# A change to a kernel

A Trainium2 kernel in Tile. Each change is traced through the code before it is run; then its result is given, and at the end why.

## The inputs

From the reference program:

~~~python
D_MODEL = 1024
BATCH = 1
SEQ = 256
DEPTH = 2
D_PLE = 256
D_POOL = 512
D_CONV = D_MODEL - D_POOL
POOL_WINDOWS = (2, 4, 8, 16)
N_POOL_GROUPS = len(POOL_WINDOWS)
POOL_GROUP_DIM = D_POOL // N_POOL_GROUPS
CONV_WIDTH = 31
D_IN_PROJ = D_POOL + 2 * D_CONV
D_FF_DENSE = 2816
N_EXPERTS = 8
TOP_K = 2
D_FF_EXPERT = 3584
N_DENSE = (DEPTH + 1) // 2
N_MOE = DEPTH // 2
DEEPNORM_ALPHA = (2.0 * DEPTH) ** 0.25
DEEPNORM_BETA = (8.0 * DEPTH) ** -0.25
LN_EPS = 1e-5
kernel_name = "hybrid_pool_conformer_moe_deepnorm"
_drawn_inputs = setup_inputs
def setup_inputs(seed: int = 0) -> dict:
    key = jax.random.key(seed)
    ks = iter(jax.random.split(key, 32))
    f32 = jnp.float32
    def nrm(shape, scale):
        return jax.random.normal(next(ks), shape, f32) * scale
    def gain(shape):
        return 1.0 + nrm(shape, 0.02)
    L = DEPTH
    return {
        "x": nrm((BATCH, SEQ, D_MODEL), 1.0),
        "p": nrm((DEPTH, BATCH, SEQ, D_PLE), 1.0),
        "w_in": nrm((L, D_MODEL, D_IN_PROJ), D_MODEL ** -0.5),
        "pool_w": nrm((L, N_POOL_GROUPS, POOL_GROUP_DIM, POOL_GROUP_DIM), POOL_GROUP_DIM ** -0.5),
        "pool_scale": gain((L, D_POOL)),
        "conv_w": nrm((L, CONV_WIDTH, D_CONV), CONV_WIDTH ** -0.5),
        "conv_b": nrm((L, D_CONV), 0.02),
        "conv_ln_g": gain((L, D_CONV)),
        "conv_ln_b": nrm((L, D_CONV), 0.02),
        "conv_pw": nrm((L, D_CONV, D_CONV), D_CONV ** -0.5),
        "w_out": nrm((L, D_MODEL, D_MODEL), DEEPNORM_BETA * D_MODEL ** -0.5),
        "ln1_g": gain((L, D_MODEL)),
        "ln1_b": nrm((L, D_MODEL), 0.02),
        "dense_w1": nrm((N_DENSE, D_MODEL, D_FF_DENSE), D_MODEL ** -0.5),
        "dense_w3": nrm((N_DENSE, D_MODEL, D_FF_DENSE), D_MODEL ** -0.5),
        "dense_w2": nrm((N_DENSE, D_FF_DENSE, D_MODEL), DEEPNORM_BETA * D_FF_DENSE ** -0.5),
        "router_w": nrm((N_MOE, D_MODEL, N_EXPERTS), D_MODEL ** -0.5),
        "exp_w1": nrm((N_MOE, N_EXPERTS, D_MODEL, D_FF_EXPERT), D_MODEL ** -0.5),
        "exp_w3": nrm((N_MOE, N_EXPERTS, D_MODEL, D_FF_EXPERT), D_MODEL ** -0.5),
        "exp_w2": nrm((N_MOE, N_EXPERTS, D_FF_EXPERT, D_MODEL), DEEPNORM_BETA * D_FF_EXPERT ** -0.5),
        "ln2_g": gain((L, D_MODEL)),
        "ln2_b": nrm((L, D_MODEL), 0.02),
        "ple_gate_w": nrm((L, D_MODEL, D_MODEL), D_MODEL ** -0.5),
        "ple_w": nrm((L, D_PLE, D_MODEL), DEEPNORM_BETA * D_PLE ** -0.5),
    }
def setup_inputs(seed=0):
    import zlib
    import numpy as np
    out = dict(_drawn_inputs(seed))
    spreads = {}
    factors = {'pool_scale': 7.327, 'conv_b': 5.899, 'conv_ln_g': 7.109, 'conv_ln_b': 8.0}
    for name, (base, spread) in spreads.items():
        noise = np.random.default_rng([zlib.crc32(name.encode()), seed]).standard_normal(out[name].shape)
        drawn = base * np.exp(spread * noise) if base else spread * noise
        out[name] = __import__('jax').numpy.asarray(drawn.astype(out[name].dtype))
    for name, factor in factors.items():
        out[name] = (out[name] * factor).astype(out[name].dtype)
    return out
~~~

## The kernel

This version passes the check below. Parts that the changes do not touch are left out, as marked.

~~~python
from contextlib import ExitStack
import numpy as np
import concourse.bass as bass
import concourse.tile as tile
from concourse import mybir
from concourse._compat import with_exitstack
F32 = mybir.dt.float32
F32R = mybir.dt.float32r
I32 = mybir.dt.int32
AF = mybir.ActivationFunctionType
ALU = mybir.AluOpType
AX = mybir.AxisListType
PSUM = bass.MemoryType.PSUM
P = 128
D = 1024
S = 256
L = 2
KD = D // P
NPOOL = 512
NCONV = 512
TAPS = 31
NG = 4
POOL_WINDOWS = (2, 4, 8, 16)
DFF = 2816
DFE = 3584
NE = 8
FE = DFE // 512
ALPHA = (2.0 * L) ** 0.25
# ... lines 29 to 105 stand in the diff
        return pacc.tile([P, 512], F32, tag="acc", name=name)
    def mmt(name):
# ... lines 108 to 133 stand in the diff
        else:
            units = [(f"e{e}_{c}", a["exp_w1"][e, c], a["exp_w3"][e, c], a["exp_w2"][e, c], 512)
                     for e in range(NE) for c in range(FE)]
        for i, (tag, w1, w3, w2, nf) in enumerate(units):
            up_items(tag, w1, w3, nf)
            if i:
                down_items(units[i - 1][0], units[i - 1][3], units[i - 1][4])
# ... lines 141 to 207 stand in the diff
            nc.vector.bn_stats(st[:, i], s_)
        mv = sm.tile([P, 2], F32, tag="mv", name="mv")
        nc.vector.bn_aggr(mv, st[:, :len(srcs)].rearrange("p a b -> p (a b)"))
        ve = sm.tile([P, 1], F32, tag="ve", name="ve")
        nc.vector.tensor_scalar_add(ve, mv[:, 1:2], EPS)
        rs = sm.tile([P, 1], F32, tag="rs", name="rs")
# ... lines 214 to 224 stand in the diff
            cs = [x[h][:, c * 512:(c + 1) * 512] for c in range(2)]
            if psums is not None:
                for c in range(2):
                    nc.vector.scalar_tensor_tensor(cs[c], cs[c], ALPHA, psums[h][c], op0=ALU.mult, op1=ALU.add)
            mu, rs = norm_scalars(cs)
            for c in range(2):
                s_ = slice(c * 512, (c + 1) * 512)
# ... lines 232 to 328 stand in the diff
        return s_
    def glu(s_, p3, nf, h, gate=None):
        g = tl(f"g{h}", [512])
        if gate is None:
            nc.vector.tensor_mul(g[:, :nf], p3[:, :nf], s_[:, :nf])
        else:
            nc.vector.scalar_tensor_tensor(g[:, :nf], p3[:, :nf], gate, s_[:, :nf], op0=ALU.mult, op1=ALU.mult)
# ... lines 336 to 379 stand in the diff
            nc.vector.tensor_copy(cc[:, h, 1:2], gate[:, h, bass.ds(e, 1)])
            nc.vector.tensor_scalar(sel[:, h], iota, cc[:, h, 0:1], None, op0=ALU.is_equal)
# ... lines 382 to 388 stand in the diff
            nc.tensor.matmul(ps[:, 0:1], sel[:, h], cc[:, h, 1:2], start=h == 0, stop=h == 1)
        gsl = tl(f"gsl{par}", [1])
        nc.vector.tensor_copy(gsl, ps[:, 0:1])
        return sel, selT, gsl
    def gather(sel, xr, par):
        xg = Split(tl(f"xH{par}", [KD, P], F32R), tl(f"xL{par}", [KD, P], F32R))
        for b in range(2):
            t = mmt("ps_xg")
            for i in range(4):
                k = b * 4 + i
                for h in range(2):
                    nc.tensor.matmul(t[:, i * P:(i + 1) * P], xr[h][:, k * P:(k + 1) * P], sel[:, h],
                                     start=h == 0, stop=h == 1)
# ... lines 402 to 410 stand in the diff
                nc.tensor.matmul(ps, selT[:, h], y.h[:, c], start=True, stop=False)
                nc.tensor.matmul(ps, selT[:, h], y.l[:, c], start=False, stop=True)
                yo = yacc[h][:, c * 512:(c + 1) * 512]
                nc.vector.tensor_add(yo, yo, ps)
# ... lines 415 to 452 stand in the diff
        gate = tl("gate", [2, NE])
        posm = tl("posm", [2, NE])
# ... lines 455 to 461 stand in the diff
                                 start=k == 0, stop=k == KD - 1)
                if not k:
                    nc.tensor.matmul(ps[:, :NE], xl, wrs[:, k, 0], start=False, stop=False)
            nc.vector.tensor_copy(lg[:, h], ps[:, NE:2 * NE])
            nc.vector.tensor_add(lg[:, h], lg[:, h], ps[:, :NE])
            lh = lg[:, h]
            rows = lh[:, :, None].to_broadcast([P, NE, NE])
            cols = lh[:, None, :].to_broadcast([P, NE, NE])
            gt = sm.tile([P, NE, NE], F32, tag="gt", name="gt")
            eq = sm.tile([P, NE, NE], F32, tag="eq", name="eq")
            nc.vector.tensor_tensor(gt, cols, rows, op=ALU.is_gt)
            nc.vector.tensor_tensor(eq, cols, rows, op=ALU.is_equal)
            nc.vector.tensor_mul(eq, eq, tie)
            nc.vector.tensor_add(gt, gt, eq)
            rank = sm.tile([P, NE], F32, tag="rank", name="rank")
            nc.vector.tensor_reduce(rank, gt, axis=AX.X, op=ALU.add)
            nc.vector.tensor_scalar(msk[:, h], rank, 2.0, None, op0=ALU.is_lt)
            mx = sm.tile([P, 8], F32, tag="mx", name="mx")
            nc.vector.max(mx, lh)
            df = sm.tile([P, 2], F32, tag="df", name="df")
            nc.vector.tensor_sub(df[:, 0:1], mx[:, 0:1], mx[:, 1:2])
            nc.vector.tensor_sub(df[:, 1:2], mx[:, 1:2], mx[:, 0:1])
            gp = sm.tile([P, 2], F32, tag="gp", name="gp")
            nc.scalar.activation(gp, df, AF.Sigmoid)
            o1 = sm.tile([P, NE], F32, tag="o1", name="o1")
            nc.vector.tensor_scalar(o1, rank, 0.0, gp[:, 0:1], op0=ALU.is_equal, op1=ALU.mult)
            nc.vector.tensor_scalar(gate[:, h], rank, 1.0, gp[:, 1:2], op0=ALU.is_equal, op1=ALU.mult)
            nc.vector.tensor_add(gate[:, h], gate[:, h], o1)
        ps = mmt("ps_pos")
        nc.tensor.matmul(ps[:, 0:NE], ltri, msk[:, 0], start=True, stop=True)
        nc.tensor.matmul(ps[:, NE:2 * NE], ones, msk[:, 0], start=True, stop=False, skip_group_check=True)
        nc.tensor.matmul(ps[:, NE:2 * NE], ltri, msk[:, 1], start=False, stop=True, skip_group_check=True)
        nc.tensor.matmul(ps[:, 2 * NE:3 * NE], ones, msk[:, 0], start=True, stop=False, skip_group_check=True)
        nc.tensor.matmul(ps[:, 2 * NE:3 * NE], ones, msk[:, 1], start=False, stop=True, skip_group_check=True)
        off = sm.tile([P, 2, NE], F32, tag="off", name="off")
        nc.vector.tensor_scalar(off, msk, -512.0, 512.0, op0=ALU.mult, op1=ALU.add)
        nc.vector.tensor_add(posm.rearrange("p h e -> p (h e)"), off.rearrange("p h e -> p (h e)"), ps[:, 0:2 * NE])
        cmax = sm.tile([P, 1], F32, tag="cmax", name="cmax")
# ... lines 500 to 506 stand in the diff
        cnt = nc.values_load(ci[0:1, 0:1], min_val=0, max_val=S)
# ... lines 508 to 513 stand in the diff
            xg = gather(sel, xr, e % 2)
            accs = [acc("y") for _ in range(2)]
# ... lines 516 to 525 stand in the diff
                prev = (e, c, accs, selT, hidden(g, 512, par))
        finish(*prev, yacc)
        xT2 = new_xT()
# ... lines 529 to 586 stand in the diff
def rows(w, r):
    K, N = w.shape
    return np.ascontiguousarray(w.reshape(K // r, r // P, P, N).transpose(0, 2, 1, 3)).reshape(K // r, P, (r // P) * N)
def part(v):
    v = v.reshape(*v.shape[:-1], v.shape[-1] // P, P)
# ... lines 592 to 607 stand in the diff
    for l in range(L):
        vec[:, l, V_CW:V_CW + 124] = part(i["conv_w"][l]).transpose(0, 2, 1).reshape(P, 124)
        for at, name in ((V_CB, "conv_b"), (V_PS, "pool_scale")):
            vec[:, l, at:at + 4] = part(i[name][l])
    o["vec"] = vec
    for name in ("ln1_g", "ln1_b", "ln2_g", "ln2_b", "conv_ln_g", "conv_ln_b"):
        o[name] = i[name]
    nch = ND
    for name in ("dense_w1", "dense_w3"):
        w = np.zeros((nch, P, 4096), np.float32)
        for c, (f0, nf) in enumerate(DENSE_CHUNKS):
            w[c, :, :KD * nf] = cols(i[name][0][:, f0:f0 + nf], nf)[0]
        o[name] = w
    w = np.zeros((nch, P, 4096), np.float32)
    for c, (f0, nf) in enumerate(DENSE_CHUNKS):
        w[c, :, :nf // P * D] = rows(i["dense_w2"][0][f0:f0 + nf], nf)[0]
    o["dense_w2"] = w
    o["router"] = i["router_w"][0].reshape(KD, P, NE).transpose(1, 0, 2)
    for name in ("exp_w1", "exp_w3"):
        o[name] = np.stack([cols(i[name][0, e], 512) for e in range(NE)])
    o["exp_w2"] = np.stack([rows(i["exp_w2"][0, e], 512) for e in range(NE)])
    return o
def kernel(**inputs):
    import concourse.bacc as bacc
    from concourse.bass_utils import run_bass_kernel_spmd
    nc = bacc.Bacc("TRN2", target_bir_lowering=False, num_devices=1)
    arrays, aps = {}, {}
    for name, v in layout(inputs).items():
        v = np.ascontiguousarray(v)
        arrays[f"in_{name}"] = v
        aps[name] = nc.dram_tensor(f"in_{name}", v.shape, mybir.dt.from_np(v.dtype), kind="ExternalInput").ap()
    out = nc.dram_tensor("out_0", (S, D), F32, kind="ExternalOutput").ap()
# ... lines 640 to 642 left out
    return r.results[0]["out_0"].reshape(1, S, D)
~~~

## The check

Each version is built for the chip and then run in the instruction-level simulator with its race detector on. The run must end, and the outputs must be finite and agree with the reference within bounds. A version can fail by a data race, a semaphore race, a deadlock, NaN or inf, wrong values, a read of memory that it has not written, or a refusal by the build. The simulator fills memory that was never written with NaN and refuses most reads of bytes that still belong to an earlier tile. Tile gives a tile its slot at its first write; tiles of one tag take their slots in the order in which the code first writes them, while other ready work may be reordered; a deadlock over slots is found when the kernel is built.

## Change 1, to the kernel above

~~~diff
--- before.py
+++ after.py
@@ -29,77 +29,77 @@
 EPS = 1e-5
 DENSE_CHUNKS = [(c * 512, min(512, DFF - c * 512)) for c in range((DFF + 511) // 512)]
 ND = len(DENSE_CHUNKS)
-WB = 7
-HB = 4
+SLOTS = 14
+HL_PRE, HL_MOE = 4, 2
+DIRECT = ("wg1", "wv1", "wu", "plw", "wo0", "pw", "ple")
 V_CW, V_CB, V_PS = 0, 124, 128
 NV = 132
-C_ID, C_MW, C_LT, C_ONE, C_IOTA, C_TIE = 0, 128, 128 + 4 * 384, 128 + 1536 + 128, 128 + 1536 + 256, 128 + 1536 + 384
+C_ID, C_LT, C_ONE, C_IOTA, C_TIE = 0, 128, 256, 384, 512
 NC_ = C_TIE + 64
 class Weights:
-    def __init__(self, nc, wp, hp):
-        self.nc, self.wp, self.hp = nc, wp, hp
-        self.items, self.parts, self.names = [], [], {}
-        self.loaded = self.made = self.freed = 0
-    def add(self, name, src, n, shapes, split=True):
-        self.items.append((src, n))
-        at = 0
-        ids = []
-        for k, w in shapes:
-            ids.append(len(self.parts))
-            self.parts.append(dict(item=len(self.items) - 1, at=at, k=k, w=w, split=split))
-            at += k * w
-        self.names.setdefault(name, []).extend(ids)
-    def _load(self, upto):
+    def __init__(self, nc, pool):
+        self.nc, self.pool = nc, pool
+        self.items, self.names = [], {}
+        self.loaded = self.made = 0
+        self.hl, self.cap = HL_PRE, 0
+    def add(self, name, src, k, n):
+        self.names.setdefault(name, []).append(len(self.items))
+        self.items.append(dict(src=src, k=k, n=n, direct=name[:-1] in DIRECT, done=False))
+    def slot(self, n, dt=F32):
+        return self.pool.tile([P, 2048], dt, tag="w", name="w")[:, :n]
+    def load(self, upto, pieces=1):
         while self.loaded < min(upto, len(self.items)):
-            src, n = self.items[self.loaded]
-            t = self.wp.tile([P, 2048], F32, tag="w", name="w")
-            self.nc.sync.dma_start(t[:, :n], src)
-            self.items[self.loaded] = t
+            it = self.items[self.loaded]
+            n = it["k"] * it["n"]
+            it["w"] = self.slot(n)
+            for i in range(pieces):
+                s = slice(i * n // pieces, (i + 1) * n // pieces)
+                self.nc.sync.dma_start(it["w"][:, s], it["src"][:, s])
             self.loaded += 1
-    def _advance(self):
+    def live(self, direct):
+        return sum(1 for it in self.items[:self.made] if it["direct"] == direct and not it["done"])
+    def advance(self, least):
         nc = self.nc
-        while self.made < len(self.parts):
-            q = self.parts[self.made]
-            split_live = sum(1 for r in self.parts[self.freed:self.made] if r["split"])
-            if q["split"] and split_live >= HB:
+        while self.made < len(self.items):
+            it = self.items[self.made]
+            if self.made > least and (self.made >= self.cap or not it["direct"] and self.live(False) >= self.hl):
                 break
-            self._load(q["item"] + 1)
-            w = self.items[q["item"]][:, q["at"]:q["at"] + q["k"] * q["w"]]
-            v = lambda t: t.rearrange("p (k n) -> p k n", k=q["k"])
-            if q["split"]:
-                n = q["k"] * q["w"]
-                h = self.hp.tile([P, 1024], F32R, tag="wh", name="wh")[:, :n]
-                nc.scalar.copy(h, w)
-                l = self.hp.tile([P, 1024], F32R, tag="wl", name="wl")[:, :n]
-                nc.vector.tensor_sub(l, w, h.bitcast(F32))
-                q["H"], q["L"] = v(h), v(l)
+            assert it["direct"] or self.live(False) < self.hl
+            self.load(self.made + 1)
+            k, n = it["k"], it["n"]
+            v = lambda t: t.rearrange("p (k n) -> p k n", k=k)
+            if it["direct"]:
+                it["F"] = v(it["w"])
             else:
-                q["F"] = v(w)
+                h, l = self.slot(k * n, F32R), self.slot(k * n, F32R)
+                for i in range(2):
+                    s = slice(i * k * n // 2, (i + 1) * k * n // 2)
+                    nc.scalar.copy(h[:, s], it["w"][:, s])
+                    nc.vector.tensor_sub(l[:, s], it["w"][:, s], h[:, s].bitcast(F32))
+                it["H"], it["L"] = v(h), v(l)
             self.made += 1
-        live = [r["item"] for r in self.parts[self.freed:self.made] if not r["split"]]
-        nxt = self.parts[self.made]["item"] if self.made < len(self.parts) else len(self.items)
-        self._load(min(live + [nxt]) + WB)
+        self.load(self.made + SLOTS - 2 * self.hl - self.live(True))
+    def allow(self, name):
+        self.cap = max(self.cap, self.names[name][-1] + 1)
     def get(self, i):
-        if i >= self.made:
-            self._advance()
-        assert i < self.made and i >= self.freed, (i, self.made, self.freed)
-        return self.parts[i]
+        self.advance(i)
+        return self.items[i]
+    def one(self, name):
+        return self.names[name][0], self.get(self.names[name][0])["F"]
     def done(self, i):
-        assert i == self.freed, (i, self.freed)
-        self.freed = i + 1
+        self.items[i]["done"] = True
 class Split:
-    def __init__(self, h, l):
-        self.h, self.l = h, l
+    def __init__(self, h, l, f=None):
+        self.h, self.l, self.f = h, l, f
     def __getitem__(self, key):
-        return self.h[key], self.l[key]
+        return Split(*(None if t is None else t[key] for t in (self.h, self.l, self.f)))
 @with_exitstack
 def trunk(ctx: ExitStack, tc: tile.TileContext, a: dict, out: bass.AP):
     nc = tc.nc
     cp = ctx.enter_context(tc.tile_pool(name="cp", bufs=1))
-    wp = ctx.enter_context(tc.tile_pool(name="wp", bufs=WB))
-    hp = ctx.enter_context(tc.tile_pool(name="hp", bufs=HB))
+    wp = ctx.enter_context(tc.tile_pool(name="wp", bufs=SLOTS))
     ap = ctx.enter_context(tc.tile_pool(name="ap", bufs=1))
-    sm = ctx.enter_context(tc.tile_pool(name="sm", bufs=4))
+    sm = ctx.enter_context(tc.tile_pool(name="sm", bufs=2))
     pacc = ctx.enter_context(tc.tile_pool(name="pacc", bufs=4, space=PSUM))
     pmm = ctx.enter_context(tc.tile_pool(name="pmm", bufs=4, space=PSUM))
     def acc(name):
@@ -108,26 +108,28 @@
         return pmm.tile([P, 512], F32, tag="mm", name=name)
     def tl(tag, shape, dt=F32):
         return ap.tile([P] + shape, dt, tag=tag, name=tag)
-    W = Weights(nc, wp, hp)
+    W = Weights(nc, wp)
     for l in range(L):
-        for n, i in (("wg", 0), ("wv", 1), ("wu", 2)):
-            for k in range(2):
-                W.add(f"{n}{l}", a["w_in"][l, i, :, k * 2048:(k + 1) * 2048], 2048, [(2, 512)] * 2)
-        W.add(f"plw{l}", a["w_small"][l, :, 2048:2560], 512, [(4, P)], split=False)
-        W.add(f"ple{l}", a["ple_w"][l], 2048, [(2, 1024)], split=False)
-        for c in range(2):
-            W.add(f"wo0{l}", a["w_out"][l, c, :, 0:2048], 2048, [(2, 512)] * 2)
-        W.add(f"pw{l}", a["w_small"][l, :, 0:2048], 2048, [(4, 512)], split=False)
-        for c in range(2):
-            W.add(f"wo1{l}", a["w_out"][l, c, :, 2048:4096], 2048, [(2, 512)] * 2)
+        for b in range(2):
+            W.add(f"wg{b}{l}", a["w_gv"][l, 0, b], KD, 256)
+            W.add(f"wv{b}{l}", a["w_gv"][l, 1, b], KD, 256)
+        for k in range(2):
+            W.add(f"wu{l}", a["w_u"][l, :, k * 2048:(k + 1) * 2048], 4, 512)
+        W.add(f"plw{l}", a["w_small"][l, :, 2048:2560], 4, P)
+        for c in range(2):
+            W.add(f"wo0{l}", a["w_out"][l, c, :, 0:2048], 4, 512)
+        for c in range(2):
+            W.add(f"ple{l}", a["ple_w"][l, c], 2, 512)
+        W.add(f"pw{l}", a["w_small"][l, :, 0:2048], 4, 512)
+        for c in range(2):
+            W.add(f"wo1{l}", a["w_out"][l, c, :, 2048:4096], 4, 512)
         def up_items(tag, w1, w3, nf):
             for t, src in (("w1", w1), ("w3", w3)):
-                n = KD * nf
-                for b in range(0, n, 2048):
-                    W.add(f"{t}{tag}", src[:, b:b + 2048], 2048, [(1024 // nf, nf)] * 2)
+                for b in range(0, KD * nf, 2048):
+                    W.add(f"{t}{tag}", src[:, b:b + 2048], 2048 // nf, nf)
         def down_items(tag, w2, nf):
             for b in range(0, nf // P * D, 2048):
-                W.add(f"w2{tag}", w2[:, b:b + 2048], 2048, [(1, D)] * 2)
+                W.add(f"w2{tag}", w2[:, b:b + 2048], 2, D)
         if l % 2 == 0:
             units = [(f"d{c}", a["dense_w1"][c], a["dense_w3"][c], a["dense_w2"][c], nf)
                      for c, (f0, nf) in enumerate(DENSE_CHUNKS)]
@@ -141,67 +143,74 @@
         down_items(units[-1][0], units[-1][3], units[-1][4])
         for c in range(2):
             for b in range(2):
-                W.add(f"gate{l}", a["ple_gate_w"][l, c, :, b * 2048:(b + 1) * 2048], 2048, [(2, 512)] * 2)
-    xf = tl("cat0", [2, KD * P])
-    xf = [xf[:, h].rearrange("p (k t) -> p k t", k=KD) for h in range(2)]
-    nc.sync.dma_start(xf[0], a["xT"][0])
-    W._load(1)
-    nc.sync.dma_start(xf[1], a["xT"][1])
+                W.add(f"gate{c}{l}", a["ple_gate_w"][l, c, :, b * 2048:(b + 1) * 2048], 4, 512)
+    def half(t, h):
+        return t[:, :, h * P:(h + 1) * P]
+    xF = tl("xF", [2, KD, P])
+    nc.sync.dma_start(xF[:, 0], a["xT"][0])
+    W.load(1, 2)
+    nc.sync.dma_start(xF[:, 1], a["xT"][1])
+    W.load(2, 2)
     con = cp.tile([P, NC_], F32, name="con")
-    nc.gpsimd.dma_start(con, a["con"])
+    nc.sync.dma_start(con, a["con"])
     vec = cp.tile([P, L, NV], F32, name="vec")
-    nc.gpsimd.dma_start(vec, a["vec"])
+    nc.sync.dma_start(vec, a["vec"])
+    W.load(6)
     xr = [tl(f"xr{h}", [D]) for h in range(2)]
-    for h in range(2):
-        nc.gpsimd.dma_start(xr[h], a["x"][h])
     ident = con[:, C_ID:C_ID + P]
-    mw = con[:, C_MW:C_MW + 1536].rearrange("p (g t) -> p g t", g=NG)
     ltri = con[:, C_LT:C_LT + P]
     ones = con[:, C_ONE:C_ONE + P]
     iota = con[:, C_IOTA:C_IOTA + P]
     tie = con[:, C_TIE:C_TIE + 64].rearrange("p (e f) -> p e f", e=NE)
     neghalf = cp.tile([P, 1], F32, name="neghalf")
     nc.vector.memset(neghalf, -0.5)
-    def split_into(dst, src, scale=None):
-        h, l = dst
-        if scale is None:
-            nc.scalar.copy(h, src)
-            nc.vector.tensor_sub(l, src, h.bitcast(F32))
-        else:
-            nc.scalar.activation(h, src, AF.Copy, scale=scale)
-            nc.vector.scalar_tensor_tensor(l, src, scale, h.bitcast(F32), op0=ALU.mult, op1=ALU.subtract)
-    def new_xT():
-        return [Split(tl(f"xH{h}", [KD, P], F32R), tl(f"xL{h}", [KD, P], F32R)) for h in range(2)]
+    def split_into(dst, src):
+        nc.scalar.copy(dst.h, src)
+        nc.vector.tensor_sub(dst.l, src, dst.h.bitcast(F32))
+        if dst.f is not None:
+            nc.scalar.copy(dst.f, src)
+    def new_xT(f=None):
+        return [Split(tl(f"xH{h}", [KD, P], F32R), tl(f"xL{h}", [KD, P], F32R), None if f is None else f[:, h])
+                for h in range(2)]
     def bank(t, n):
         return t[:, :n * P].rearrange("p (i t) -> p i t", i=n)
+    def transposes(src, n):
+        t = mmt("tr")
+        for i in range(n):
+            nc.tensor.transpose(t[:, i * P:(i + 1) * P], src[:, i * P:(i + 1) * P], ident)
+        return bank(t, n)
     def to_xT(dst, src, c):
-        t = mmt("tr")
-        for i in range(4):
-            nc.tensor.transpose(t[:, i * P:(i + 1) * P], src[:, c * 512 + i * P:c * 512 + (i + 1) * P], ident)
-        split_into(dst[:, 4 * c:4 * c + 4, :], bank(t, 4))
-    def mm3(ps, xs, ws, start, stop):
-        xh, xl = xs
-        wh, wl = ws
-        nc.tensor.matmul(ps, xh, wh, start=start, stop=False)
-        nc.tensor.matmul(ps, xh, wl, start=False, stop=False)
-        nc.tensor.matmul(ps, xl, wh, start=False, stop=stop)
-    def proj(name, pss, xs, nk=KD, k0=0, byhalf=False, first=True, last=True):
+        split_into(dst[:, 4 * c:4 * c + 4, :], transposes(src[:, c * 512:(c + 1) * 512], 4))
+    def mm(ps, x, it, cols, start, stop):
+        if it["direct"]:
+            nc.tensor.matmul(ps, x.f, it["F"][cols], start=start, stop=stop)
+        else:
+            wh, wl = it["H"][cols], it["L"][cols]
+            nc.tensor.matmul(ps, x.h, wh, start=start, stop=False)
+            nc.tensor.matmul(ps, x.h, wl, start=False, stop=False)
+            nc.tensor.matmul(ps, x.l, wh, start=False, stop=stop)
+    ALL = slice(None)
+    def proj(ids, ps, x, k0=0, first=True, last=True):
+        at = k0
+        for n, i in enumerate(ids):
+            it = W.get(i)
+            for j in range(it["k"]):
+                mm(ps[:, :it["n"]], x[:, at, :], it, (ALL, j), first and n == 0 and j == 0,
+                   last and n == len(ids) - 1 and j == it["k"] - 1)
+                at += 1
+    def both(name, pss, xs, k0=0, byhalf=False, first=True, last=True):
         ids = W.names[name]
-        order = [(i, h) for h in range(len(xs)) for i in range(len(ids))] if byhalf else \
-                [(i, h) for i in range(len(ids)) for h in range(len(xs))]
-        per = W.parts[ids[0]]["k"]
-        n = W.parts[ids[0]]["w"]
-        ncb = len(ids) * per // nk
-        for i, h in order:
-            q = W.get(ids[i])
-            c, kk = divmod(i * per, nk)
-            for j in range(per):
-                k = kk + j
-                ps = pss[h] if ncb == 1 else pss[h][c]
-                mm3(ps[:, :n], xs[h][:, k0 + k, :], (q["H"][:, j], q["L"][:, j]),
-                    first and k == 0, last and k == nk - 1)
-            if h == len(xs) - 1:
-                W.done(ids[i])
+        if byhalf:
+            for ps, x in zip(pss, xs):
+                proj(ids, ps, x, k0, first, last)
+        else:
+            at = k0
+            for n, i in enumerate(ids):
+                for ps, x in zip(pss, xs):
+                    proj([i], ps, x, at, first and n == 0, last and n == len(ids) - 1)
+                at += W.items[i]["k"]
+        for i in ids:
+            W.done(i)
     def norm_scalars(srcs):
         st = sm.tile([P, 2, 6], F32, tag="st", name="st")
         for i, s_ in enumerate(srcs):
@@ -214,11 +223,12 @@
         nc.gpsimd.tensor_tensor(rs, ve, neghalf, op=ALU.pow)
         return mv[:, 0:1], rs
     def gains(l, name, n, tag):
-        g = tl(f"{tag}g", [n])
-        nc.gpsimd.dma_start(g, a[name + "_g"][l:l + 1, :].to_broadcast([P, n]))
-        b = tl(f"{tag}b", [n])
-        nc.gpsimd.dma_start(b, a[name + "_b"][l:l + 1, :].to_broadcast([P, n]))
-        return g, b
+        r = []
+        for s in "gb":
+            t = tl(f"{tag}{s}", [n])
+            nc.gpsimd.dma_start(t, a[f"{name}_{s}"][l:l + 1, :].to_broadcast([P, n]))
+            r.append(t)
+        return r
     def residual_norm(gb, x, psums, xT):
         g, b = gb
         for h in range(2):
@@ -232,97 +242,117 @@
                 nc.vector.scalar_tensor_tensor(cs[c], cs[c], mu, g[:, s_], op0=ALU.subtract, op1=ALU.mult)
                 nc.vector.scalar_tensor_tensor(cs[c], cs[c], rs, b[:, s_], op0=ALU.mult, op1=ALU.add)
                 to_xT(xT[h], x[h], c)
+    def embedding(l, ple, pT, c):
+        i = W.names[f"ple{l}"][c]
+        w = W.get(i)["F"]
+        for h in range(2):
+            ps = mmt("ps_ple")
+            for k in range(2):
+                nc.tensor.matmul(ps, pT[:, k, h * P:(h + 1) * P], w[:, k, :], start=k == 0, stop=k == 1)
+            nc.scalar.copy(ple[h][:, c * 512:(c + 1) * 512], ps)
+        W.done(i)
     def mixer(l, xT, xr):
-        cgb = gains(l, "conv_ln", NCONV, "c")
-        gb = gains(l, "ln1", D, "n")
+        W.allow(f"wu{l}")
+        vT = []
+        for ct in range(4):
+            vT.append(tl(f"m{ct}", [32 + S]))
+            nc.gpsimd.memset(vT[ct][:, 0:32], 0.0)
+        mw = []
+        for i, s in enumerate("gb"):
+            mw.append(tl(f"n{s}", [2, 384]))
+            nc.gpsimd.dma_start(mw[i], a["mw"][i])
         pT = tl("pT", [2, S])
         nc.gpsimd.dma_start(pT, a["pT"][l])
-        ps = [mmt("ps_g") for h in range(2)]
-        proj(f"wg{l}", ps, xT, byhalf=True)
-        sig = []
-        for h in range(2):
-            sig.append(tl(f"s{h}", [512]))
-            nc.scalar.activation(sig[h], ps[h], AF.Sigmoid)
-        vT = tl("vT", [4, 32 + S])
-        nc.gpsimd.memset(vT[:, :, 0:32], 0.0)
-        ps = [mmt("ps_v") for h in range(2)]
-        proj(f"wv{l}", ps, xT)
-        for h in range(2):
-            nc.vector.tensor_mul(sig[h], ps[h], sig[h])
-            t = mmt("tr")
-            for i in range(4):
-                nc.tensor.transpose(t[:, i * P:(i + 1) * P], sig[h][:, i * P:(i + 1) * P], ident)
-            nc.scalar.copy(vT[:, :, 32 + h * P:32 + (h + 1) * P], bank(t, 4))
-        u = []
-        ps = [mmt("ps_u") for h in range(2)]
-        proj(f"wu{l}", ps, xT)
-        for h in range(2):
-            u.append(tl(f"g{h}", [512]))
-            nc.scalar.copy(u[h], ps[h])
-        cat = Split(tl("cat0", [KD, S], F32R), tl("cat1", [KD, S], F32R))
-        dT = tl("dT", [NG, S])
-        i = W.names[f"plw{l}"][0]
-        plw = W.get(i)["F"]
-        for g in range(NG):
-            ps = mmt("ps_d")
-            nc.tensor.matmul(ps[:, :S], u[0][:, g * P:(g + 1) * P], mw[:, g, 0:S], start=True, stop=False)
-            nc.tensor.matmul(ps[:, P:S], u[1][:, g * P:(g + 1) * P], mw[:, g, S:S + P], start=False, stop=True)
-            nc.scalar.copy(dT[:, g, :], ps[:, :S])
-            ps2 = mmt("ps_y")
-            nc.tensor.matmul(ps2[:, :S], plw[:, g, :], dT[:, g, :], start=True, stop=True)
-            split_into(cat[:, g, :], ps2[:, :S], scale=vec[:, l, V_PS + g:V_PS + g + 1])
-        W.done(i)
-        ple = [tl(f"ple{h}", [D]) for h in range(2)]
-        i = W.names[f"ple{l}"][0]
-        wple = W.get(i)["F"]
-        for h in range(2):
-            for c in range(2):
-                ps = mmt("ps_ple")
-                for k in range(2):
-                    nc.tensor.matmul(ps, pT[:, k, h * P:(h + 1) * P], wple[:, k, c * 512:(c + 1) * 512],
-                                     start=k == 0, stop=k == 1)
-                nc.scalar.copy(ple[h][:, c * 512:(c + 1) * 512], ps)
-        W.done(i)
-        mix = [[acc("ps_o") for c in range(2)] for h in range(2)]
-        cats = [Split(cat.h[:, :, h * P:(h + 1) * P], cat.l[:, :, h * P:(h + 1) * P]) for h in range(2)]
+        cgb = gains(l, "conv_ln", NCONV, "c")
+        if l == 0:
+            for h in range(2):
+                nc.gpsimd.dma_start(xr[h], a["x"][h])
+        v = [tl(f"s{h}", [512]) for h in range(2)]
         yc = tl("yc", [4, S])
-        for ct in range(4):
+        def conv(ct):
             for t in range(TAPS):
                 w1 = vec[:, l, V_CW + ct * TAPS + t:V_CW + ct * TAPS + t + 1]
-                src = vT[:, ct, 2 + t:2 + t + S]
+                src = vT[ct][:, 2 + t:2 + t + S]
                 if t == 0:
                     nc.vector.tensor_scalar(yc[:, ct], src, w1, vec[:, l, V_CB + ct:V_CB + ct + 1],
                                             op0=ALU.mult, op1=ALU.add)
                 else:
                     nc.vector.scalar_tensor_tensor(yc[:, ct], src, w1, yc[:, ct], op0=ALU.mult, op1=ALU.add)
-        proj(f"wo0{l}", mix, cats, nk=4, last=False)
-        ipw = W.names[f"pw{l}"][0]
-        pw = W.get(ipw)["F"]
+        for b in range(2):
+            for h in range(2):
+                pg, pv = acc("ps_g"), acc("ps_v")
+                proj(W.names[f"wg{b}{l}"], pg, xT[h])
+                vb = v[h][:, b * 256:(b + 1) * 256]
+                nc.scalar.activation(vb, pg[:, :256], AF.Sigmoid)
+                proj(W.names[f"wv{b}{l}"], pv, xT[h])
+                nc.vector.tensor_mul(vb, pv[:, :256], vb)
+                t = transposes(vb, 2)
+                for i in range(2):
+                    nc.scalar.copy(vT[2 * b + i][:, 32 + h * P:32 + (h + 1) * P], t[:, i])
+            for n in ("wg", "wv"):
+                W.done(W.names[f"{n}{b}{l}"][0])
+            conv(b)
+        conv(2)
+        conv(3)
+        u = [tl(f"g{h}", [512]) for h in range(2)]
+        ps = [acc("ps_u") for h in range(2)]
+        both(f"wu{l}", ps, xT)
+        for h in range(2):
+            nc.scalar.copy(u[h], ps[h])
+        catP = tl("cat", [NG, S])
+        i, plw = W.one(f"plw{l}")
+        for g in range(NG):
+            m = mw[g // 2][:, g % 2]
+            ps = mmt("ps_d")
+            nc.tensor.matmul(ps[:, :S], u[0][:, g * P:(g + 1) * P], m[:, 0:S], start=True, stop=False)
+            nc.tensor.matmul(ps[:, P:S], u[1][:, g * P:(g + 1) * P], m[:, S:S + P], start=False, stop=True)
+            nc.scalar.copy(catP[:, g, :], ps[:, :S])
+        for g in range(NG):
+            ps = mmt("ps_y")
+            nc.tensor.matmul(ps[:, :S], plw[:, g, :], catP[:, g, :], start=True, stop=True)
+            nc.scalar.activation(catP[:, g, :], ps[:, :S], AF.Copy, scale=vec[:, l, V_PS + g:V_PS + g + 1])
+        W.done(i)
+        gb = gains(l, "ln1", D, "n")
+        mix = [[acc("ps_o") for c in range(2)] for h in range(2)]
+        for c in range(2):
+            i = W.names[f"wo0{l}"][c]
+            for h in range(2):
+                proj([i], mix[h][c], Split(None, None, half(catP, h)), last=False)
+            W.done(i)
+        ple = [tl(f"ple{h}", [D]) for h in range(2)]
+        if l == 0:
+            for c in range(2):
+                embedding(l, ple, pT, c)
+        W.allow(f"wo1{l}")
+        ipw, pw = W.one(f"pw{l}")
+        catC = [Split(tl(f"gH{h}", [4, P], F32R), tl(f"gL{h}", [4, P], F32R)) for h in range(2)]
         for h in range(2):
             t = mmt("ps_t")
             for ct in range(4):
                 nc.tensor.transpose(t[:, ct * P:(ct + 1) * P], yc[:, ct, h * P:(h + 1) * P], ident)
             mu, rs = norm_scalars([t])
-            yn = tl(f"s{h}", [512])
+            yn = v[h]
             nc.vector.scalar_tensor_tensor(yn, t, mu, cgb[0], op0=ALU.subtract, op1=ALU.mult)
             nc.vector.scalar_tensor_tensor(yn, yn, rs, cgb[1], op0=ALU.mult, op1=ALU.add)
             nc.scalar.activation(yn, yn, AF.Silu)
-            t = mmt("tr")
-            for i in range(4):
-                nc.tensor.transpose(t[:, i * P:(i + 1) * P], yn[:, i * P:(i + 1) * P], ident)
             sT = tl(f"g{h}", [4, P])
-            nc.vector.tensor_copy(sT, bank(t, 4))
+            nc.scalar.copy(sT, transposes(yn, 4))
             ps = mmt("ps_pw")
             for m in range(4):
                 for k in range(4):
                     nc.tensor.matmul(ps[:, m * P:(m + 1) * P], pw[:, k, m * P:(m + 1) * P], sT[:, k],
                                      start=k == 0, stop=k == 3)
-            split_into(cats[h][:, 4:8, :], bank(ps, 4))
+            split_into(catC[h], bank(ps, 4))
+            for c in range(2):
+                proj([W.names[f"wo1{l}"][c]], mix[h][c], catC[h], first=False)
         W.done(ipw)
-        proj(f"wo1{l}", mix, cats, nk=4, k0=4, byhalf=True, first=False)
+        for i in W.names[f"wo1{l}"]:
+            W.done(i)
         xT1 = new_xT()
+        if l % 2 == 0:
+            W.allow("w3d0")
         residual_norm(gb, xr, mix, xT1)
-        return xT1, ple
+        return xT1, ple, pT
     def silu(p1, nf, h):
         s_ = tl(f"s{h}", [512])
         nc.scalar.activation(s_[:, :nf], p1[:, :nf], AF.Silu)
@@ -336,44 +366,59 @@
         return g
     def hidden(g, nf, h):
         n = nf // P
-        t = mmt("tr")
-        for i in range(n):
-            nc.tensor.transpose(t[:, i * P:(i + 1) * P], g[:, i * P:(i + 1) * P], ident)
         gT = Split(tl(f"gH{h}", [4, P], F32R), tl(f"gL{h}", [4, P], F32R))
-        split_into(gT[:, :n, :], bank(t, n))
+        split_into(gT[:, :n, :], transposes(g, n))
         return gT
-    def down(tag, accs, gTs, first, last, byhalf=False):
-        ids = W.names["w2" + tag]
-        order = [(j, h) for h in range(len(gTs)) for j in range(len(ids))] if byhalf else \
-                [(j, h) for j in range(len(ids)) for h in range(len(gTs))]
-        for j, h in order:
-            q = W.get(ids[j])
-            for c in range(2):
-                cs = slice(c * 512, (c + 1) * 512)
-                mm3(accs[h][c], gTs[h][:, j, :], (q["H"][:, 0, cs], q["L"][:, 0, cs]),
-                    first and j == 0, last and j == len(ids) - 1)
-            if h == len(gTs) - 1:
-                W.done(ids[j])
+    def down(ids, accs, gT, first, last):
+        for n, i in enumerate(ids):
+            it = W.get(i)
+            for j in range(2):
+                for c in range(2):
+                    mm(accs[c], gT[:, 2 * n + j, :], it, (ALL, j, slice(c * 512, (c + 1) * 512)),
+                       first and n == 0 and j == 0, last and n == len(ids) - 1 and j == 1)
     def dense(l, xT, xr):
         gb = gains(l, "ln2", D, "n")
         accs = [[acc("f") for _ in range(2)] for _ in range(2)]
+        W.allow(f"gate1{l}")
         prev = None
         for c, (f0, nf) in enumerate(DENSE_CHUNKS):
-            p1 = [mmt("p1") for h in range(2)]
-            proj(f"w1d{c}", p1, xT, byhalf=c == 0)
-            ss = [silu(p1[h], nf, h) for h in range(2)]
-            p3 = [mmt("p3") for h in range(2)]
-            proj(f"w3d{c}", p3, xT)
-            gs = [glu(ss[h], p3[h], nf, h) for h in range(2)]
-            if prev is not None:
-                down(f"d{c - 1}", accs, prev, c == 1, False)
-            prev = [hidden(gs[h], nf, h) for h in range(2)]
-        down(f"d{ND - 1}", accs, prev, False, True, byhalf=True)
+            if c == 0:
+                p1, p3, gs = [None] * 2, [None] * 2, [None] * 2
+                for h in range(2):
+                    p1[h], p3[h] = mmt("p1"), mmt("p3")
+                    proj(W.names["w1d0"], p1[h], xT[h])
+                    s_ = silu(p1[h], nf, h)
+                    proj(W.names["w3d0"], p3[h], xT[h])
+                    gs[h] = glu(s_, p3[h], nf, h)
+                for n in ("w1d0", "w3d0"):
+                    for i in W.names[n]:
+                        W.done(i)
+            else:
+                p1 = [mmt("p1") for h in range(2)]
+                both(f"w1d{c}", p1, xT)
+                ss = [silu(p1[h], nf, h) for h in range(2)]
+                p3 = [mmt("p3") for h in range(2)]
+                both(f"w3d{c}", p3, xT)
+                gs = [glu(ss[h], p3[h], nf, h) for h in range(2)]
+                if c < ND - 1:
+                    ids = W.names[f"w2d{c - 1}"]
+                    for n, i in enumerate(ids):
+                        for h in range(2):
+                            down([i], accs[h], prev[h][:, 2 * n:2 * n + 2, :], c == 1 and n == 0, False)
+                        W.done(i)
+            if c < ND - 1:
+                prev = [hidden(gs[h], nf, h) for h in range(2)]
+        ids = [W.names[f"w2d{ND - 2}"], W.names[f"w2d{ND - 1}"]]
+        for h in range(2):
+            down(ids[0], accs[h], prev[h], False, False)
+            down(ids[1], accs[h], hidden(gs[h], nf, h), False, True)
+        for i in ids[0] + ids[1]:
+            W.done(i)
         xT2 = new_xT()
         residual_norm(gb, xr, accs, xT2)
         return xT2
     def select(e, posm, gate, base, par):
-        sel = tl(f"sel{par}", [2, P])
+        sel = tl(f"m{par}", [2, P])
         cc = tl(f"cc{par}", [2, 2])
         for h in range(2):
             nc.vector.tensor_scalar_add(cc[:, h, 0:1], posm[:, h, bass.ds(e, 1)], -float(base))
@@ -382,7 +427,7 @@
         ps = mmt("ps_sel")
         for h in range(2):
             nc.tensor.transpose(ps[:, h * P:(h + 1) * P], sel[:, h], ident)
-        selT = tl(f"selT{par}", [2, P], F32R)
+        selT = tl(f"m{2 + par}", [2, P], F32R)
         nc.scalar.copy(selT, bank(ps, 2))
         ps = mmt("ps_gsl")
         for h in range(2):
@@ -402,9 +447,9 @@
             split_into(xg[:, b * 4:b * 4 + 4, :], bank(t, 4))
         return xg
     def scatter(selT, accs, yacc):
-        y = Split(tl("yH", [2, 512], F32R), tl("yL", [2, 512], F32R))
-        for c in range(2):
-            split_into(y[:, c], accs[c])
+        y = Split(tl("cat", [2, 512], F32R), tl("yc", [2, 512], F32R))
+        for c in range(2):
+            split_into(y[:, c, :], accs[c])
         for h in range(2):
             for c in range(2):
                 ps = mmt("ps_sc")
@@ -415,39 +460,37 @@
     def extra(e, posm, gate, xr, yacc):
         sel, selT, gsl = select(e, posm, gate, P, 0)
         xg = gather(sel, xr, 0)
-        xf = tl("cat1x", [KD, P]) if False else None
         accs = [acc("y") for _ in range(2)]
-        def part(name, c, lo):
-            t = tl("dT" if lo % 2048 else "yc", [1024])
-            nc.sync.dma_start(t, a[name][bass.ds(e, 1), c, :, lo:lo + 1024].rearrange("o p f -> (o p) f"))
-            return split_part(t)
-        def split_part(t):
-            h = hp.tile([P, 1024], F32R, tag="wh", name="wh")
-            l = hp.tile([P, 1024], F32R, tag="wl", name="wl")
-            split_into((h, l), t)
-            return h.rearrange("p (k n) -> p k n", k=2), l.rearrange("p (k n) -> p k n", k=2)
+        def item(name, c, b, k):
+            w = tl("yc", [1024])
+            nc.sync.dma_start(w, a[name][bass.ds(e, 1), c, :, b * 1024:(b + 1) * 1024].rearrange("o p f -> (o p) f"))
+            s = Split(tl("cat", [1024], F32R), tl("ng", [1024], F32R))
+            split_into(s, w)
+            v = lambda t: t.rearrange("p (k n) -> p k n", k=k)
+            return dict(direct=False, H=v(s.h), L=v(s.l))
         for c in range(FE):
             pp = []
             for name in ("exp_w1", "exp_w3"):
                 ps = mmt("po")
-                for i in range(4):
-                    wh, wl = part(name, c, i * 1024)
+                for b in range(4):
+                    it = item(name, c, b, 2)
                     for j in range(2):
-                        k = i * 2 + j
-                        mm3(ps, xg[:, k, :], (wh[:, j], wl[:, j]), k == 0, k == KD - 1)
+                        k = b * 2 + j
+                        mm(ps, xg[:, k, :], it, (ALL, j), k == 0, k == KD - 1)
                 pp.append(ps)
             gT = hidden(glu(silu(pp[0], 512, 0), pp[1], 512, 0, gsl), 512, 0)
-            for j in range(4):
-                wh, wl = part("exp_w2", c, j * 1024)
+            for b in range(4):
+                it = item("exp_w2", c, b, 1)
                 for n in range(2):
-                    mm3(accs[n], gT[:, j, :], (wh[:, n], wl[:, n]), c == 0 and j == 0, c == FE - 1 and j == 3)
+                    mm(accs[n], gT[:, b, :], it, (ALL, 0, slice(n * 512, (n + 1) * 512)),
+                       c == 0 and b == 0, c == FE - 1 and b == 3)
         scatter(selT, accs, yacc)
-    def moe(l, xT, xr):
+    def moe(l, xT, xr, ple, pT):
+        W.hl = HL_MOE
         wr = tl("wr", [KD, NE])
         nc.gpsimd.dma_start(wr, a["router"])
         wrs = tl("wrs", [KD, 2, NE], F32R)
-        split_into((wrs[:, :, 0], wrs[:, :, 1]), wr)
-        gb = gains(l, "ln2", D, "n")
+        split_into(Split(wrs[:, :, 0], wrs[:, :, 1]), wr)
         lg = tl("lg", [2, NE])
         msk = tl("msk", [2, NE])
         gate = tl("gate", [2, NE])
@@ -455,7 +498,7 @@
         for h in range(2):
             ps = mmt("ps_r")
             for k in range(KD):
-                xh, xl = xT[h][:, k, :]
+                xh, xl = xT[h].h[:, k, :], xT[h].l[:, k, :]
                 if k:
                     nc.tensor.matmul(ps[:, :NE], xl, wrs[:, k, 0], start=False, stop=False)
                 nc.tensor.matmul(ps[:, :2 * NE], xh, wrs[:, k].rearrange("p a e -> p (a e)"),
@@ -500,7 +543,7 @@
         nc.vector.tensor_reduce(cmax, ps[:, 2 * NE:3 * NE], axis=AX.X, op=ALU.max)
         ci = sm.tile([P, 1], I32, tag="ci", name="ci")
         nc.vector.tensor_copy(ci, cmax)
-        yacc2 = tl("cat0", [2, D])
+        yacc2 = tl("xF", [2, D])
         yacc = [yacc2[:, h] for h in range(2)]
         for h in range(2):
             nc.vector.tensor_scalar_mul(yacc[h], xr[h], ALPHA)
@@ -508,6 +551,10 @@
         with tc.If(cnt > P):
             with tc.For_i(0, NE, 1) as e:
                 extra(e, posm, gate, xr, yacc)
+        for c in range(2):
+            embedding(l, ple, pT, c)
+        W.cap = len(W.items)
+        gb = gains(l, "ln2", D, "n")
         prev = None
         for e in range(NE):
             sel, selT, gsl = select(e, posm, gate, 0, e % 2)
@@ -516,10 +563,10 @@
             for c in range(FE):
                 par = c % 2
                 p1 = mmt("p1")
-                proj(f"w1e{e}_{c}", [p1], [xg])
+                both(f"w1e{e}_{c}", [p1], [xg])
                 s_ = silu(p1, 512, par)
                 p3 = mmt("p3")
-                proj(f"w3e{e}_{c}", [p3], [xg])
+                both(f"w3e{e}_{c}", [p3], [xg])
                 g = glu(s_, p3, 512, par, gsl)
                 if prev is not None:
                     finish(*prev, yacc)
@@ -529,58 +576,58 @@
         residual_norm(gb, yacc, None, xT2)
         return xT2, yacc
     def finish(e, c, accs, selT, gT, yacc):
-        down(f"e{e}_{c}", [accs], [gT], c == 0, c == FE - 1)
+        ids = W.names[f"w2e{e}_{c}"]
+        for n, i in enumerate(ids):
+            down([i], accs, gT[:, 2 * n:2 * n + 2, :], c == 0 and n == 0, c == FE - 1 and n == 1)
+            W.done(i)
         if c == FE - 1:
             scatter(selT, accs, yacc)
     def embed_gate(l, xT, xr, ple, last):
-        pss = [[acc("ps_gate") for c in range(2)] for h in range(2)]
-        proj(f"gate{l}", pss, xT, byhalf=True) if False else None
-        ids = W.names[f"gate{l}"]
-        for h in range(2):
-            pass
-        xTn = None if last else new_xT()
-        half = len(ids) // 2
-        for c in range(2):
-            W.names["_g"] = ids[c * half:(c + 1) * half]
-            proj("_g", [pss[h][c] for h in range(2)], xT, byhalf=True)
+        xTn = None if last else new_xT(tl("xF", [2, KD, P]))
+        W.allow(f"gate1{l}" if last else f"wv0{l + 1}")
+        for c in range(2):
+            cs = slice(c * 512, (c + 1) * 512)
+            pss = [acc("ps_gate") for h in range(2)]
+            both(f"gate{c}{l}", pss, xT, byhalf=True)
             for h in range(2):
-                cs = slice(c * 512, (c + 1) * 512)
                 sg = tl(f"s{h}", [512])
-                nc.scalar.activation(sg, pss[h][c], AF.Sigmoid)
+                nc.scalar.activation(sg, pss[h], AF.Sigmoid)
                 nc.vector.tensor_mul(sg, sg, ple[h][:, cs])
-                xo = tl(f"xr{h}", [D]) if False else xr[h]
-                nc.vector.tensor_add(xo[:, cs], sg, xr[h][:, cs])
+                nc.vector.tensor_add(xr[h][:, cs], sg, xr[h][:, cs])
                 if last:
-                    nc.sync.dma_start(out[h * P:(h + 1) * P, cs], xo[:, cs])
+                    nc.sync.dma_start(out[h * P:(h + 1) * P, cs], xr[h][:, cs])
         if not last:
             for h in range(2):
                 for c in range(2):
                     to_xT(xTn[h], xr[h], c)
         return xTn
-    xT = new_xT()
+    W.allow("wv00")
+    xT = new_xT(xF)
     for h in range(2):
-        split_into(xT[h][:, :, :], xf[h])
+        s = Split(xT[h].h, xT[h].l)
+        split_into(s, xF[:, h])
     for l in range(L):
-        xT, ple = mixer(l, xT, xr)
+        xT, ple, pT = mixer(l, xT, xr)
         if l % 2 == 0:
             xT = dense(l, xT, xr)
         else:
-            xT, xr = moe(l, xT, xr)
+            xT, xr = moe(l, xT, xr, ple, pT)
         xT = embed_gate(l, xT, xr, ple, l == L - 1)
 def constants():
     con = np.zeros((P, NC_), np.float32)
     con[:, C_ID:C_ID + P] = np.eye(P)
     s = np.arange(S)[:, None]
     t = np.arange(S)[None, :]
-    for g, w in enumerate(POOL_WINDOWS):
-        m = np.where((t - s >= 0) & (t - s < w), 1.0 / np.minimum(t + 1, w), 0.0) - (t == s)
-        con[:, C_MW + g * 384:C_MW + g * 384 + S] = m[:P]
-        con[:, C_MW + g * 384 + S:C_MW + (g + 1) * 384] = m[P:, P:]
     con[:, C_LT:C_LT + P] = s[:P] < t[:, :P]
     con[:, C_ONE:C_ONE + P] = 1.0
     con[:, C_IOTA:C_IOTA + P] = np.arange(P)
     con[:, C_TIE:] = (np.arange(NE)[None, :] < np.arange(NE)[:, None]).reshape(1, 64)
-    return con
+    mw = np.zeros((NG, P, 384), np.float32)
+    for g, w in enumerate(POOL_WINDOWS):
+        m = np.where((t - s >= 0) & (t - s < w), 1.0 / np.minimum(t + 1, w), 0.0) - (t == s)
+        mw[g, :, :S] = m[:P]
+        mw[g, :, S:] = m[P:, P:]
+    return con, mw.reshape(2, 2, P, 384).transpose(0, 2, 1, 3)
 def cols(w, n):
     K, N = w.shape
     return np.ascontiguousarray(w.reshape(K // P, P, N // n, n).transpose(2, 1, 0, 3)).reshape(N // n, P, (K // P) * n)
@@ -592,16 +639,17 @@
     return np.moveaxis(v, -1, 0)
 def layout(i):
     i = {k: np.asarray(v) for k, v in i.items()}
-    o = {"con": constants()}
+    o = dict(zip(("con", "mw"), constants()))
     x = i["x"][0]
     o["x"] = x.reshape(2, P, D)
     o["xT"] = x.reshape(2, P, KD, P).transpose(0, 3, 2, 1).reshape(2, P, KD, P)
     o["pT"] = np.stack([i["p"][l, 0].T.reshape(2, P, S).transpose(1, 0, 2) for l in range(L)])
     w_in = i["w_in"]
-    o["w_in"] = np.stack([np.stack([cols(w_in[l][:, b:b + 512], 512)[0] for b in (1024, 512, 0)]) for l in range(L)])
+    o["w_gv"] = np.stack([np.stack([cols(w_in[l][:, b:b + 512], 256) for b in (1024, 512)]) for l in range(L)])
+    o["w_u"] = np.stack([cols(w_in[l][:, :512], 512)[0] for l in range(L)])
     o["w_small"] = np.stack([np.concatenate([cols(i["conv_pw"][l], 512)[0],
                                              i["pool_w"][l].transpose(1, 0, 2).reshape(P, 512)], 1) for l in range(L)])
-    o["ple_w"] = np.stack([cols(i["ple_w"][l], D)[0] for l in range(L)])
+    o["ple_w"] = np.stack([cols(i["ple_w"][l], 512) for l in range(L)])
     o["w_out"] = np.stack([cols(i["w_out"][l], 512) for l in range(L)])
     o["ple_gate_w"] = np.stack([cols(i["ple_gate_w"][l], 512) for l in range(L)])
     vec = np.zeros((P, L, NV), np.float32)
~~~

### Trace

1. Hunks in order.
- `Weights`: one pool `wp`, tag `w`, `SLOTS = 14` slots of [128, 2048] now hold raw, H and L tiles. `DIRECT` items stay fp32. `cap` and `hl` gate the prefetch, and `sm` drops to 2 bufs.
- Item list: `wg{b}`/`wv{b}` become 8×256, `ple` splits per column half, and `gate{c}{l}` is new.
- Prologue: `xF`, the new `mm`, `proj`, `both` and `transposes`.
- `gains`: the same DMAs written as a loop.
- `mixer`: tags `m0..m3`, `ng`/`nb` (for `mw`), `cat`, `gH`/`gL`; `embedding` is split out.
- `dense`, `down`: regrouped.
- `select`, `scatter`, `extra`: reuse of tags `m*`, `cat`, `yc`, `ng`.
- `moe`: `hl = 2`, `yacc2` on tag `xF`, `gains` and `embedding` moved after the `If`.
- `embed_gate`, main loop, `constants`, `layout`: `xF` copy, `mw`, `w_gv`, `w_u`.

2. Which items are direct? `name[:-1]` maps `wg10` to `wg1` (direct), `wg00` to `wg0` (split), `wo00` to `wo0` (direct), `wo10` to `wo1` (split), `ple1` to `ple` (direct). Layer 0 indices: 0 wg0, 1 wv0, 2 wg1, 3 wv1, 4-5 wu, 6 plw, 7-8 wo0, 9-10 ple, 11 pw, 12-13 wo1, then 14-17 `w1d0`/`w3d0`. In `mm`, direct items read `x.f`. The first `xT = new_xT(xF)` carries `f`, and `xTn` carries it for layer 1, written by `nc.scalar.copy(dst.f, src)`. `wo0` receives `Split(None, None, half(catP, h))`. Every direct matmul in `mm` therefore pairs fp32 with fp32.

3. SBUF per partition, in bytes. `wp` 14×8192 = 114688. `ap`: xF 8192, xr 8192, xH/xL 16384, m0-3 4608, ng/nb 8192, pT 2048, cg/cb 4096, s 4096, yc 4096, g 4096, cat 4096, ple 8192, gH/gL 8192, which is 84480. Small tags (wr 256, wrs 512, lg/msk/gate/posm 256, cc, gsl) add about 1150. `cp`: 2304+1056+32 = 3392. `sm`: about 850×2 = 1700. The total is about 205410 against 208 KiB = 212992, the usable figure in the Trainium skill's "SBUF — State Buffer". The margin is about 7 KiB.

4. Does `wp` run out of its 14 slots in layer 0?
- The prologue loads raw items 0-5 (6 slots). `get(0)` with cap 6 splits 0 and 1 and makes 2-5: raw 2-5 plus four H/L give 8, and the two raws free once they are split.
- `load(6+14-8-4=8)` adds raw 6 and 7 for 10 slots, with a peak of 12.
- Later `get`s keep unmade raws plus live directs at 6 or fewer, and H/L at 2×4 = 8 or fewer, for 14.
- At `one("pw0")`, cap is 14. Items 11-13 are made, and raws load to 14+6-1 = 19: 1+4+5 = 10 slots.
- At `get(14)`, cap is 18 and nothing is live. Items 14-17 are split: 5 raws plus 8 H/L is 13 or fewer, and then raws 18-23 plus 8 give exactly 14.
- A new H is requested only with live ≤ 3: 6 raws + 6 + 2 = 14.
Each slot being waited for is freed by splits or matmuls that the code has already written.

5. Does the `assert` in `advance` hold? In dense c = 0, four items are live with `hl` 4, and all are done before `get` of `w1d1`. In the final dense block, `w2d4` has 2 items and `w2d5` (nf 256) has 1, so 3 of its own are live. In `moe` with `hl = 2`, `both` needs its two items live together. After `w1` is done, live is 0 and `w3` makes two; `finish` frees one item at a time. Slots are 10 raws + 4 = 14. The assert never fires.

6. Does prefetch cross the `If` badly? `allow("wo11")` caps `made`, so on entry to `moe` the live directs are the two `ple1` items, joined by raw prefetches. `extra` takes no `wp` tile; it uses `yc`, `cat` and `ng`. Their earlier tiles (conv output, `catP`, the ln1 gain) have all their readers before the `If`, and `gains(l, "ln2")` now writes `ng` after it. Inside `extra`, the last `cat` H tile is read by `mm` before `scatter` writes `cat` again, so no cycle forms.

7. Single-buffer tag chains.
- `ng`/`nb`: `mw` is read by `ps_d`, and only afterwards does `gains(l, "ln1")` write the tags. The earlier GpSimd-queue DMAs (`pT`, `cgb`, `xr`) precede that DMA in the code.
- `m*`: `vT` is finished after `conv(3)`. `conv(1)` runs at b = 1, but `vT[1]` was filled for both halves at b = 0. `vT[2]` and `vT[3]` are filled before `conv(2)`. `selT` on `m{2+par}` for expert e is read by its scatter during e+1, before the select of e+2.
- `xF`: the layer-1 tile is last read by `wu1`, and `yacc2` is written later in `moe`. With `last`, no new tile is made.
- `gH`/`gL`: in dense, `hidden(gs[h])` follows `down(ids[0], ..., prev[h])` for the same h.
- `xr` at l = 0 is loaded in `mixer`; its first read is in `residual_norm`.
- `sm` with 2 bufs: each tag is used at most once per h, and its readers precede the next use.

8. PSUM. `pacc`: `pg` and `pv` rotate, each released by the sigmoid or the mul. `ps_u` is released by the copies, and then `mix` holds all 4 banks with no other `acc` until the norm. `pmm` in dense c ≥ 1: 2 `p1` + 2 `p3` = 4, released before `transposes`. `mix[h][c]` starts at wo0 j = 0 and stops at wo1 j = 3, one group per bank. `ps_pw` opens four groups in sequence, each closed before the next `start`. By the Trainium skill's "PSUM — Partial Sum Buffer", `start` clears bits and not data, so the finished columns survive. In `ps_d` the second matmul adds onto columns 128-256, which the first matmul set.

9. Indices. `cols(.., 256)` gives [2, P, 2048], read as k = 8, n = 256. `both` advances `at` by `k`: wu uses 0-3 then 4-7, and dense nf = 256 has one item with k = 8. `w2` items are (2, D), and `down([i], ..., prev[:, 2n:2n+2])` indexes j = 0, 1 with an inner n of 0. The outer `first` is `c == 1 and n == 0`. `ids[1]` reads gT blocks 0-1, which `hidden` writes with n = 2. `mw.reshape(2,2,P,384).transpose(0,2,1,3)` gives `mw[g//2][:, g%2]`. `catP` is rewritten in place from `ps_y`, after the matmul that reads it. `wo0` covers rows 0-511 (pool) and `wo1` rows 512-1023 (conv). `embedding` runs once per column half in each layer, before `embed_gate`. `pT` and `ple` are not retagged in between.

10. Operands. Each new VectorE instruction has at most one PSUM input. The GpSimd `memset` targets SBUF. F32R tiles are written by ScalarE and VectorE, and the DMAs write F32 tiles only, so no cast falls on the sync queue. The `If` count lines 500-507 are only partly printed and add no new name.

11. Weighing. No fault is shown on the printed lines. The riskiest place is the 14-slot `w` tag, which is full at several points. It is closed by `self.load(self.made + SLOTS - 2 * self.hl - self.live(True))`, together with the `live(False) >= self.hl` break. The next risks are the tags shared with the `If` body and the 7 KiB SBUF margin. The forecast is a pass.

Verdict before the run: it passes the check (chance of passing: 72 in 100).

### Result

The version passed the check.

## Why change 1 passed

A near version deadlocked:

~~~text
DeadlockException: Deadlock detected!
Tile w_3104 (needed by I-3046, BassTileConditionalBlock from kernel.py::553) is waiting for a slot of tag 'w' (without tag= or offset=, a tile's tag is its name) of pool 'wp' (bufs=14); only 5 of that tag's slots are held (by w_2626, w_2647, w_2721, w_2723, w_2725), but this control-flow block can't start until as many are free as its body uses.
Tile cc1_6996 (needed by I-6997, InstTensorScalarPtr from kernel.py::424) is waiting for a slot of tag 'cc1' (without tag= or offset=, a tile's tag is its name) of pool 'ap' (bufs=1); all of that tag's slots are held by cc1_4974.
[cut]
~~~

From that version to this one (the hunks that bear on the fault; one other is left out):

~~~diff
--- before.py
+++ after.py
@@ -463,7 +463,7 @@
         accs = [acc("y") for _ in range(2)]
         def item(name, c, b, k):
-            w = W.slot(2048)
-            nc.sync.dma_start(w, a[name][bass.ds(e, 1), c, :, b * 2048:(b + 1) * 2048].rearrange("o p f -> (o p) f"))
-            s = Split(W.slot(2048, F32R), W.slot(2048, F32R))
+            w = tl("yc", [1024])
+            nc.sync.dma_start(w, a[name][bass.ds(e, 1), c, :, b * 1024:(b + 1) * 1024].rearrange("o p f -> (o p) f"))
+            s = Split(tl("cat", [1024], F32R), tl("ng", [1024], F32R))
             split_into(s, w)
             v = lambda t: t.rearrange("p (k n) -> p k n", k=k)
@@ -493,5 +492,4 @@
         wrs = tl("wrs", [KD, 2, NE], F32R)
         split_into(Split(wrs[:, :, 0], wrs[:, :, 1]), wr)
-        gb = gains(l, "ln2", D, "n")
         lg = tl("lg", [2, NE])
         msk = tl("msk", [2, NE])
@@ -557,4 +555,5 @@
             embedding(l, ple, pT, c)
         W.cap = len(W.items)
+        gb = gains(l, "ln2", D, "n")
         prev = None
         for e in range(NE):
~~~

The weakest place was tag `w` of pool `wp` at the conditional block in `moe`. As the message puts it, this control-flow block can't start until as many slots of tag `w` are free as its body uses.

In the near version `item` took its raw, H and L tiles with `W.slot(2048)` and `W.slot(2048, F32R)`, so the body of `tc.If(cnt > P)` needed `w` slots. Five of the 14 were held, leaving 9, and the block waited. Five matches the code's state there: two live `ple1` items plus three prefetched raw items, read only after the block (likely the tiles named). The `cc1` line is likely a consequence.

This version stages through `w = tl("yc", [1024])` and `Split(tl("cat", [1024], F32R), tl("ng", [1024], F32R))`, so the body takes no `w` slot. Those one-slot tags must be free at entry. `yc` and `cat` are last read in `mixer`. `ng` is free only because `gb = gains(l, "ln2", D, "n")` now follows the block; left before it, the gain would hold `ng` until `residual_norm`, likely blocking the same way (not run).

Outside the block, `self.load(self.made + SLOTS - 2 * self.hl - self.live(True))` and the `self.live(False) >= self.hl` break keep demand at 14 or fewer. The simulator pass settles nothing about the chip.

The trace in hindsight. Step 6 decided it: `extra` takes no `wp` tile, and `gains` writes `ng` only after the `If`. Step 11 ranked this behind the 14-slot count; the near version failed at the block.

Step 3 is low in "about 850×2 = 1700" and so in "about 205410". With the 32-byte padding it applied to `neghalf`, the fourteen `sm` tags give 960×2 = 1920. The total is 205632, and the margin about 7,200 bytes, so "The margin is about 7 KiB" stands.

The result settles SBUF space and the slot budget. Step 4 is false in "At `get(14)`, cap is 18": `dense` runs `W.allow(f"gate1{l}")` before its first `get`, so the cap is 51, and what stops the split after item 17 is the `self.live(False) >= self.hl` break; the slot count stands. Step 10 is false in "only partly printed": lines 500-506 stand in the diff and line 507 in the listing.

To carry over. When a change moves tiles between tags around a Tile `If` block, list every tag its body allocates and check that no tile written before the block and read only after it holds the slots the body needs, prefetched weights and early-loaded gains included.
